# A change to a kernel

A Trainium2 kernel in raw Bass. Each change is traced through the code before it is run; then its result is given, and at the end why.

## The inputs

From the reference program:

~~~python
D_MODEL = 1024
BATCH = 1
SEQ = 256
DEPTH = 2
HEAD_DIM = 64
MIX_WIDTH = D_MODEL
MOBA_HEADS = 6
MLSTM_HEADS = 4
SWA_Q_HEADS = 6
SWA_KV_HEADS = 2
MOBA_WIDTH = MOBA_HEADS * HEAD_DIM
MLSTM_WIDTH = MLSTM_HEADS * HEAD_DIM
SWA_Q_WIDTH = SWA_Q_HEADS * HEAD_DIM
SWA_KV_WIDTH = SWA_KV_HEADS * HEAD_DIM
MOBA_BLOCK = 256
MOBA_TOPK = 3
MOBA_Q_CHUNK = 64
MLSTM_CHUNK = 64
CONV_WIDTH = 4
SWA_WINDOW = 128
ROPE_THETA = 10000.0
D_FF = 4 * D_MODEL
NORM_EPS = 1e-6
IN_SPLITS = (MOBA_WIDTH, MOBA_WIDTH, MOBA_WIDTH, SWA_Q_WIDTH, SWA_KV_WIDTH, SWA_KV_WIDTH, 2 * MLSTM_WIDTH, MLSTM_WIDTH, MLSTM_WIDTH, MLSTM_HEADS, MLSTM_HEADS)
IN_WIDTH = sum(IN_SPLITS)
RET_HEADS = D_MODEL // 128
RET_QK_DIM = 64
RET_V_DIM = 128
RET_QK = RET_HEADS * RET_QK_DIM
RET_V = RET_HEADS * RET_V_DIM
CHUNK = 128
ROPE_BASE = 10000.0
POOL_WINDOWS = (2, 4, 8, 16)
POOL_GROUPS = len(POOL_WINDOWS)
POOL_DIM = D_MODEL // 2
POOL_GROUP_DIM = POOL_DIM // POOL_GROUPS
N_BRANCH = 2
N_MOD = 6
def setup_inputs(seed=0):
    out = dict(first_inputs(seed))
    for name, value in second_inputs(seed + 1).items():
        if name != "x":
            out[name + "_2"] = value
    return out
def setup_inputs(seed=0):
    import zlib
    import numpy as np
    out = dict(_drawn_inputs(seed))
    spreads = {}
    factors = {'conv_b': 4.173,
     'igate_b': 35.783,
     'mlstm_norm': 4.624,
     'moba_q_norm': 8.0,
     'moba_k_norm': 8.0,
     'swa_q_norm': 8.0,
     'swa_k_norm': 8.0,
     'swa_sinks': 3.728,
     'b_ada_2': 8.0,
     'norm1_2': 8.0,
     'pool_scale_2': 6.306,
     'norm2_2': 8.0,
     'final_norm_2': 8.151}
    for name, (base, spread) in spreads.items():
        noise = np.random.default_rng([zlib.crc32(name.encode()), seed]).standard_normal(out[name].shape)
        drawn = base * np.exp(spread * noise) if base else spread * noise
        out[name] = __import__('jax').numpy.asarray(drawn.astype(out[name].dtype))
    for name, factor in factors.items():
        out[name] = (out[name] * factor).astype(out[name].dtype)
    return out
~~~

## The kernel

This version passes the check below. Parts that the changes do not touch are left out, as marked.

~~~python
from contextlib import ExitStack
import concourse.bass as bass
from concourse import mybir
F32 = mybir.dt.float32
F32R = mybir.dt.float32r
ACT = mybir.ActivationFunctionType
ALU = mybir.AluOpType
AX = mybir.AxisListType.X
ds = bass.ds
P = 128
D = 1024
S = 256
KT = D // P
LAYERS = 2
SLOTS = 4
EPS = 1e-6
HD = 64
# ... lines 18 to 20 left out
A_UNITS = A_PROJ + A_OUT + A_UP + A_DOWN // 4
# ... lines 22 to 29 left out
B_UNITS = B_PROJ + B_RET + B_POOL + B_OUT + B_FFN + B_FFO // 4
B_Q, B_K, B_V, B_G, B_PIN, B_ARET, B_APOOL = 0, 4, 8, 16, 24, 28, 36
FFO_PARTS = (6, 6, 5, 5)
FFO_AT = (0, 6, 12, 17)
# ... lines 34 to 43 left out
def shape_constants():
# ... lines 45 to 57 left out
    ang = t.astype(f)[None, :] * inv[p % (HD // 2)][:, None]
# ... lines 59 to 66 left out
    for h in range(4):
        c[h, K_SEL + h * P:K_SEL + (h + 1) * P] = 1.0
        c[h, K_PAIR + h * HD:K_PAIR + (h + 1) * HD] = 1.0
# ... lines 70 to 78 left out
        self.eng, self.sem, self.base, self.n = eng, sem, base, 0
# ... lines 80 to 85 left out
    def link(self, ins):
        self.wait(self.done(ins))
def program(nc, consts, x, ln1, w_in, conv_w, conv_b, igate_b, fgate_b, mlstm_norm, moba_q_norm, moba_k_norm,
# ... lines 89 to 92 left out
    with ctx:
        def sb(name, shape, dt=F32, stack=ctx):
            return stack.enter_context(nc.sbuf_tensor(name, shape, dt))
        def sem(name):
            return ctx.enter_context(nc.semaphore(name))
# ... lines 98 to 104 left out
        y_hi = sb("y_hi", [P, KT, S], F32R)
        y_lo = sb("y_lo", [P, KT, S], F32R)
# ... lines 107 to 115 left out
        lgate = sb("lgate", [4, 2])
        ones4 = sb("ones4", [4, S])
        sinkrow = sb("sinkrow", [1, 12])
        sink = sb("sink", [P, 12])
# ... lines 120 to 125 stand in the diff
        ssq = sb("ssq", [P, S])
        spare = sb("spare", [P, 2])
        wgrp = sb("wgrp", [P, LAYERS * 4, P])
        with ExitStack() as first:
# ... lines 130 to 149 left out
        with ExitStack() as mix_a:
# ... lines 151 to 162 left out
            rv = sb("rv", [P, 2, 512], F32, mix_a)
            rr = sb("rr", [P, 2, 512], F32, mix_a)
            r_tmp = sb("r_tmp", [P, 512], F32, mix_a)
            st_mx = sb("st_mx", [P, 2, 2], F32, mix_a)
            st_nb = sb("st_nb", [P, 2, 2], F32, mix_a)
            st_den = sb("st_den", [P, 2, 2], F32, mix_a)
            st_es = sb("st_es", [P, 2, 2], F32, mix_a)
            st_rec = sb("st_rec", [P, 2, 2], F32, mix_a)
# ... lines 171 to 174 left out
            marg = sb("marg", [P, 2, 384], F32, mix_a)
            mw = sb("mw", [P, 2, 384], F32, mix_a)
        with ExitStack() as mix_b:
            projb = sb("projb", [P, 44, S], F32, mix_b)
            vtokb = sb("vtokb", [P, 4, 4, P], F32, mix_b)
# ... lines 180 to 185 stand in the diff
        blk = con[:, K_BLK:K_BLK + P]
        rotm = con[:, K_ROT:K_ROT + P]
        swpm = con[:, K_SWP:K_SWP + P]
        cos = con[:, K_COS:K_COS + S]
# ... lines 190 to 192 left out
        acc = ctx.enter_context(nc.psum_tensor("acc", [P, SLOTS, 512], F32))
        mx = ctx.enter_context(nc.psum_tensor("mx", [P, 4, 512], F32))
# ... lines 195 to 197 left out
        slab_used = sem("slab_used")
        acc_free = sem("acc_free")
# ... lines 200 to 226 left out
        chain_a = sem("chain_a")
        chain_b = sem("chain_b")
        chain_up = sem("chain_up")
        chain_ffn = sem("chain_ffn")
        chain_ret = sem("chain_ret")
# ... lines 232 to 238 stand in the diff
        f_abs = sem("f_abs"); f_ln = sem("f_ln"); f_M = sem("f_M"); f_G = sem("f_G"); f_E = sem("f_E")
        f_bc = sem("f_bc"); f_bcsb = sem("f_bcsb"); f_uc = sem("f_uc"); f_ucsb = sem("f_ucsb")
        f_exp = sem("f_exp"); ml_v = sem("ml_v"); ml_ln = sem("ml_ln"); ml_rs = sem("ml_rs")
# ... lines 242 to 248 stand in the diff
        b_rot = sem("b_rot"); b_rope = sem("b_rope"); b_vt = sem("b_vt"); b_vsb = sem("b_vsb")
        b_s = sem("b_s"); b_p = sem("b_p"); b_ret = sem("b_ret"); b_sq = sem("b_sq"); b_ss = sem("b_ss")
        b_r = sem("b_r"); b_y = sem("b_y"); b_gx = sem("b_gx"); b_ax = sem("b_ax")
        b_pool = sem("b_pool"); b_grp = sem("b_grp"); b_z = sem("b_z"); b_mrg = sem("b_mrg")
# ... lines 253 to 260 left out
        def _(sp):
# ... lines 262 to 280 left out
            for n, v in enumerate((moba_q_norm, moba_k_norm, swa_q_norm, swa_k_norm)):
                for half in range(2):
                    sp.dma_start(rows[100 + 2 * n:102 + 2 * n, 1, half * HD:(half + 1) * HD], v).then_inc(s_rows, 16)
# ... lines 284 to 341 left out
        def _(pool):
            nc.gpsimd.memset(raw[:, 0:2], 0.0).then_inc(lo_ready, SLOTS)
            nc.gpsimd.memset(ada_acc[:, 0, 2:4], 0.0).then_inc(slab_used, SLOTS)
            nc.gpsimd.memset(ada_acc[:, 0, 6:8], 0.0).then_inc(ada_sum, 2)
            nc.gpsimd.memset(ada_acc[:, 0, 8:10], 0.0).then_inc(g_used, 2)
# ... lines 347 to 359 left out
        def _(act):
            def split(Q, js=(0, 1, 2, 3), kts=(KT,) * 4):
                for j in js:
                    act.wait_ge(landed[j], Q * 16 + 16)
                    act.wait_ge(slab_used, Q * 4 + j + 1)
                    nc.scalar.activation(w_hi[:, j, 0:kts[j]], raw[:, j, 0:kts[j]], ACT.Copy).then_inc(hi_ready, 1)
            def norm_squares(v, x0):
                for kt in range(KT):
# ... lines 368 to 370 left out
                    nc.scalar.activation(tmp4[:, kt % 4], xT[:, kt], ACT.Square).then_inc(n_sq, 1)
                act.wait_ge(n_var, v + 1)
                rsqrt_seed(rstd[:], var[:], n_ln, n_rs, v)
            def norm_scaled(v, x0, ready, gain, early, late):
                def hi(kt):
# ... lines 376 to 378 left out
                    nc.scalar.activation(h_hi[:, kt, 0:S], xT[:, kt], ACT.Copy, scale=gain(kt)).then_inc(n_hi, 1)
                def square(kt):
                    if kt >= 4:
                        act.wait_ge(n_acc, v * KT + kt - 3)
                    nc.scalar.activation(tmp4[:, kt % 4], xT[:, kt], ACT.Square).then_inc(n_sq, 1)
# ... lines 384 to 394 left out
                rsqrt_seed(rstd[:], var[:], n_ln, n_rs, v)
            def rsqrt_seed(r, x, ln_done, done, n):
                nc.scalar.activation(r, x, ACT.Ln).then_inc(ln_done, 1)
                act.wait_ge(ln_done, n + 1)
                nc.scalar.activation(r, r, ACT.Exp, scale=-0.5).then_inc(done, 1)
# ... lines 400 to 408 left out
            with act.Fori(0, LAYERS) as l:
                q0 = l * A_QUADS
                u0 = l * A_UNITS + KT
                def split_one(i):
                    split(q0 + i // 4, (i % 4,))
                def values(b):
                    act.wait_ge(v_t, l * 3 + b + 1)
                    nc.scalar.activation(vtok[:, b].rearrange("p a n -> p (a n)"), mx[:, 3 if b else 2], ACT.Copy).then_inc(v_sb, 1)
                def head_square(g):
                    act.wait_ge(acc_free, u0 + (12, 14, 16, 21, 23)[g])
                    if g == 0:
                        act.wait_ge(ml_ss, l + 1)
                    if g >= 2:
                        act.wait_ge(qk_ss, l * 5 + g - 1)
# ... lines 423 to 432 stand in the diff
                        act.wait_ge(ml_nd, l * 4 + h - 1)
                    nc.scalar.activation(mw[:, h % 2], marg[:, h % 2], ACT.Exp, scale=-1.0).then_inc(ml_w, 1)
                norm_scaled(l * 2, l * A_UNITS, (nxa_ready, l + 1), lambda k: nx_a[:, k:k + 1], lambda: split(q0, (0, 1, 2)),
# ... lines 436 to 439 left out
                nc.scalar.activation(g_e[:], g_a[:], ACT.Exp).then_inc(f_exp, 1)
                act.wait_ge(f_exp, l + 1)
                nc.scalar.activation(g_a[:], g_e[:], ACT.Ln, bias=1.0).then_inc(f_ln, 1)
# ... lines 443 to 445 left out
                nc.scalar.activation(g_E[:], g_G[:], ACT.Exp, scale=-1.0).then_inc(f_E, 1)
                split_one(9)
                for n in range(2):
                    act.wait_ge(f_bc, l * 3 + n + 1)
                    nc.scalar.activation(mbc[:, 2 * n:2 * n + 2].rearrange("p h t -> p (h t)"), mx[:, 1 + n],
                                         ACT.Copy).then_inc(f_bcsb, 1)
                split_one(10)
                act.wait_ge(f_bc, l * 3 + 3)
                nc.scalar.activation(ebc, mx[:, 0], ACT.Copy).then_inc(f_bcsb, 1)
# ... lines 455 to 457 left out
                act.wait_ge(acc_free, u0 + 8)
# ... lines 459 to 472 left out
                nc.scalar.activation(sqq[:, 0], mh, ACT.Square).then_inc(ml_sq, 1)
                split_one(19)
                act.wait_ge(ml_v, l + 1)
                rsqrt_seed(rr[:, 0], rv[:, 0], ml_ln, ml_rs, l)
# ... lines 477 to 497 left out
                nc.scalar.activation(skswap[:], mx[:, 3, 0:S], ACT.Copy).then_inc(swp_sb, 1)
                def exps(h):
                    i = h % 2
                    act.wait_ge(at_nb, l * 12 + h + 1)
# ... lines 502 to 524 stand in the diff
                    for j in range(4):
                        split(q0 + 9 + it, (j,))
                        act.wait_ge(acc_free, u0 + 32 + it * 4 + j + 1)
                        nc.scalar.activation(u_hi[:, ds(it * 4 + j, 1)], tmp4[:, j % 2].unsqueeze(1), ACT.Square).then_inc(u_hi_ready, 1)
                with act.Fori(17, A_QUADS) as q:
                    split(q0 + q)
            with act.Fori(0, LAYERS) as l:
                q0 = l * B_QUADS + LAYERS * A_QUADS
                u0 = l * B_UNITS + LAYERS * A_UNITS + KT
# ... lines 534 to 539 left out
                def values(g):
                    act.wait_ge(b_vt, l * 4 + g + 1)
                    nc.scalar.activation(vtokb[:, g].rearrange("p a n -> p (a n)"), mx[:, 2 + g % 2], ACT.Copy).then_inc(b_vsb, 1)
# ... lines 543 to 551 left out
                for q in range(4):
# ... lines 553 to 555 left out
                    nc.scalar.activation(sqb[:], mx[:, 2], ACT.Square).then_inc(b_sq, 1)
# ... lines 557 to 559 left out
                    rsqrt_seed(rb[:], bv[:], b_ln, b_rs, l * 4 + q)
                    if q == 0:
                        act.wait_ge(acc_free, u0 + 24)
# ... lines 563 to 569 left out
                act.wait_ge(acc_free, u0 + B_PROJ)
# ... lines 571 to 577 left out
                norm_scaled(l * 2 + 5, u0 + 56, (g_ready, l + LAYERS + 1), lambda k: lv[:, 16 + k:17 + k],
                            lambda: split(q0 + 16, (0, 1)), lambda: split(q0 + 16, (2, 3)))
                nc.scalar.preload_act_table(ACT.Silu)
                with act.Fori(0, 11) as it:
                    for i in range(2):
                        act.wait_ge(g_scaled, l * 22 + it * 2 + i + 1)
                        nc.scalar.activation(tmp4[:, i], tmp4[:, i], ACT.Silu, bias=shift_w[:, 2 * i:2 * i + 1]).then_inc(g_exp, 1)
                        split(q0 + 17 + it, (2 * i, 2 * i + 1))
                with act.Fori(28, B_QUADS) as q:
                    split(q0 + q, kts=FFO_PARTS)
# ... lines 588 to 590 left out
        def _(dve):
            V = nc.vector
            def refine(c, r, x, t, wait=True):
                c.link(V.tensor_tensor(t, r, r, ALU.mult))
                c.link(V.scalar_tensor_tensor(t, t, -0.5, x, ALU.mult, ALU.mult))
                m = c.done(V.scalar_tensor_tensor(r, t, 1.5, r, ALU.add, ALU.mult))
                if wait:
                    c.wait(m)
            def norm_rstd(c, v, wait=True):
                for k in range(KT):
                    dve.wait_ge(n_sq, v * KT + k + 1)
                    if k:
                        dve.wait_ge(n_acc, v * KT + k)
                        V.tensor_tensor(ssq[:], ssq[:], tmp4[:, k % 4], ALU.add).then_inc(n_acc, 1)
# ... lines 605 to 607 left out
                V.tensor_scalar(var[:], mx[:, 0, 0:S], D * EPS, None, ALU.add).then_inc(n_var, 1)
                dve.wait_ge(n_rs, v + 1)
                refine(c, rstd[:], var[:], rs_tmp[:], wait)
# ... lines 611 to 621 left out
            def ada_products(l, a, slot, turn):
# ... lines 623 to 626 left out
                for k in range(1, KT):
                    ins = V.scalar_tensor_tensor(ada_acc[:, slot], ada[:, slot, k], cact[:, k:k + 1], ada_acc[:, slot],
                                                 ALU.mult, ALU.add)
# ... lines 630 to 633 left out
            def ada_columns(l, a, slot):
                e = l * ADA + a
                dve.wait_ge(ada_col, e + 1)
                V.tensor_tensor(modT[:, ds(e * 2, 2)], mx[:, 3, 2 * slot:2 * slot + 2],
# ... lines 638 to 643 stand in the diff
                V.tensor_copy(xT[:, 2 * b:2 * b + 2].rearrange("p k t -> p (k t)"), mx[:, b]).then_inc(acc_free, 2)
            dve.wait_ge(boot_t, 5)
            boot.link(V.tensor_copy(vecT[:], acc[:, 0, 0:VECS]))
            boot.link(V.tensor_scalar(vecT[:, 0:V_C], vecT[:, 0:V_C], float(D) ** 0.5, None, ALU.mult))
            boot.link(V.tensor_scalar(vecT[:, V_MLN:VECS], vecT[:, V_MLN:VECS], float(HD) ** 0.5, None, ALU.mult))
            V.tensor_copy(nx_a[:], vecT[:, V_LN1:V_LN1 + KT]).then_inc(nxa_ready, 1)
            dve.wait_ge(boot_t, 6)
            boot.link(V.tensor_copy(sink[:], acc[:, 1, 0:12]))
            dve.wait_ge(boot_a, 1)
            dve.wait_ge(s_small, 48)
            with dve.Fori(0, LAYERS) as l:
# ... lines 655 to 662 left out
                c.done(V.tensor_copy(lsink[:], sink[:, ds(l * 6, 6)]))
# ... lines 664 to 666 left out
                u0 = l * A_UNITS + KT
                def to_sbuf(*slabs):
                    for i in slabs:
                        dve.wait_ge(slab_used, (q0 + i // 4) * 4 + i % 4 + 1 + SLOTS)
                        if i < 2:
                            V.tensor_tensor((gi, gf)[i][:], acc[0:4, i, 0:S], rstd[0:4], ALU.mult).then_inc(acc_free, 1)
                        else:
                            V.tensor_tensor(proj[:, A_ORDER[i]], acc[:, i % 4, 0:S], rstd[:], ALU.mult).then_inc(acc_free, 1)
                def convolve(j):
                    for k in range(4):
                        src = proj[:, C_XQK + k]
                        w = lambda tap: lv[:, 20 + tap * 4 + k:21 + tap * 4 + k]
                        if j == 0:
                            marks[k] = c.done(V.tensor_scalar(cv[:, k], src, w(3), lv[:, 16 + k:17 + k], ALU.mult, ALU.add))
                        else:
                            c.wait(marks[k])
                            ins = V.scalar_tensor_tensor(cv[:, k, j:], src[:, 0:S - j], w(3 - j), cv[:, k, j:],
                                                         ALU.mult, ALU.add)
                            if j < 3 or k < 3:
                                marks[k] = c.done(ins)
                            else:
                                ins.then_inc(cv_ready, 1)
                                dve.wait_ge(cv_ready, l + 1)
                groups = QK_GROUPS
# ... lines 691 to 703 stand in the diff
                                                     ALU.mult, ALU.mult)
                    ins.then_inc(qk_n, 1)
                    dve.wait_ge(qk_n, l * 5 + g + 1)
                def rope(g):
                    pair = proj[:, groups[g]:groups[g] + 2]
                    dve.wait_ge(qk_n, l * 5 + g + 1)
# ... lines 710 to 713 left out
                    V.tensor_tensor(pair, pair, rot[:].rearrange("p (c t) -> p c t", c=2), ALU.add).then_inc(qk_rope, 1)
                    dve.wait_ge(qk_rope, l * 5 + g + 1)
                def arguments(h):
# ... lines 717 to 720 left out
                    V.scalar_tensor_tensor(marg[:, i, 0:S], mbc[:, h], nucol[:, h:h + 1], con[:, K_MT:K_MT + S],
                                           ALU.add, ALU.add)
                    V.scalar_tensor_tensor(marg[:, i, S:384], mbc[:, h, P:S], nucol[:, 4 + h:5 + h], con[:, K_MT:K_MT + P],
                                           ALU.add, ALU.add).then_inc(ml_arg, 1)
                    dve.wait_ge(ml_arg, l * 4 + h + 1)
                def weigh(h):
                    dve.wait_ge(ml_s, l * 4 + h + 1)
                    dve.wait_ge(ml_w, l * 4 + h + 1)
                    V.scalar_tensor_tensor(mw[:, h % 2], mx[:, h % 2, 0:384], HD ** -0.5, mw[:, h % 2],
# ... lines 730 to 732 left out
                to_sbuf(0, 1)
                dve.wait_ge(acc_free, u0 + 2)
                c.done(V.tensor_scalar(gi[:], gi[:], lgate[:, 0:1], None, ALU.add))
                c.link(V.tensor_scalar(gf[:], gf[:], lgate[:, 1:2], None, ALU.add))
                V.scalar_tensor_tensor(g_a[:], gf[:], -1.0, gf[:], ALU.mult, ALU.min).then_inc(f_abs, 1)
                dve.wait_ge(f_abs, l + 1)
                to_sbuf(2)
                dve.wait_ge(f_ln, l + 1)
                c.link(V.scalar_tensor_tensor(gf[:], gf[:], 0.0, g_a[:], ALU.min, ALU.subtract))
                c.link(V.tensor_tensor_scan(g_F[:], ones4[:], gf[:], 0.0, ALU.mult, ALU.add))
# ... lines 743 to 745 left out
                V.tensor_tensor(g_G[:], g_F[:], g_M[:], ALU.add).then_inc(f_G, 1)
                dve.wait_ge(f_G, l + 1)
                to_sbuf(3, 4, 5)
                V.tensor_copy(nx_a[:], vecT[:, ds(l * KT + V_LN1 + KT, KT)]).then_inc(nxa_ready, 1)
                c.done(V.scalar_tensor_tensor(nx[:, 0:KT], modT[:, KT:2 * KT], 1.0, vecT[:, V_N1:V_N1 + KT], ALU.add, ALU.mult))
                V.tensor_copy(nx[:, KT:], modT[:, 0:KT]).then_inc(nx_ready, 1)
                dve.wait_ge(acc_free, u0 + 6)
# ... lines 753 to 755 left out
                to_sbuf(6)
                convolve(2)
                to_sbuf(7)
# ... lines 759 to 764 left out
                to_sbuf(8, 9)
                weigh(0)
                to_sbuf(10)
                arguments(2)
                weigh(1)
                to_sbuf(11)
# ... lines 771 to 773 left out
                to_sbuf(12)
                dve.wait_ge(ml_nd, l * 4 + 4)
                dve.wait_ge(f_bcsb, l * 3 + 3)
                c.link(V.scalar_tensor_tensor(r_tmp[:], mx[:, 3], -1.0, ebc, ALU.mult, ALU.max))
                c.link(V.tensor_tensor(r_tmp[:], mx[:, 3], r_tmp[:], ALU.max))
                to_sbuf(13)
                c.link(V.reciprocal(r_tmp[:], r_tmp[:]))
                to_sbuf(14)
                c.link(V.tensor_tensor(mh, mx[:, 2], r_tmp[:], ALU.mult))
# ... lines 783 to 786 left out
                to_sbuf(15)
                dve.wait_ge(ml_ss, l + 1)
                V.tensor_scalar(rv[:, 0], mx[:, 0], HD * EPS, None, ALU.add).then_inc(ml_v, 1)
                dve.wait_ge(ml_v, l + 1)
                to_sbuf(16)
                dve.wait_ge(ml_rs, l + 1)
                refine(c, rr[:, 0], rv[:, 0], r_tmp[:])
                for k in range(2):
                    c.link(V.scalar_tensor_tensor(mh[:, k * S:(k + 1) * S], mh[:, k * S:(k + 1) * S], lv[:, 36 + k:37 + k],
                                                  rr[:, 0, k * S:(k + 1) * S], ALU.mult, ALU.mult))
                mh2 = mh.rearrange("p (c t) -> p c t", c=2)
# ... lines 798 to 817 stand in the diff
                rope(3)
                rope(4)
                def maxima(h):
# ... lines 821 to 823 left out
                    if h >= 2:
                        dve.wait_ge(at_e, l * 12 + h - 1)
                    V.tensor_tensor(sm[:, i], mx[:, i, 0:384], con[:, mask:mask + 384], ALU.add).then_inc(at_m, 1)
                    dve.wait_ge(at_m, l * 12 + h + 1)
                    c.done(V.tensor_reduce(st_mx[:, i, 0:1], sm[:, i, 0:P], AX, ALU.max))
                    c.link(V.tensor_reduce(st_mx[:, i, 1:2], sm[:, i, P:384], AX, ALU.max))
                    if h >= 6:
                        ins = V.tensor_scalar(st_nb[:, i], st_mx[:, i], -HD ** -0.5, lnegsink[:, h - 6:h - 5], ALU.mult, ALU.min)
                    else:
                        ins = V.tensor_scalar(st_nb[:, i], st_mx[:, i], -HD ** -0.5, None, ALU.mult)
                    ins.then_inc(at_nb, 1)
                    dve.wait_ge(at_nb, l * 12 + h + 1)
# ... lines 836 to 852 stand in the diff
                maxima(1)
                for h in range(12):
                    probabilities(h)
# ... lines 856 to 862 left out
                dve.wait_ge(slab_used, (q0 + 7) * 4 + 4 + SLOTS)
                for k in range(KT):
                    V.tensor_tensor(xT[:, k], acc[:, k // 2, k % 2 * S:(k % 2 + 1) * S], xT[:, k], ALU.add).then_inc(acc_free, 1)
                norm_scaled(l * 2 + 1, lambda k: lv[:, 8 + k:9 + k])
                with dve.Fori(0, 4) as it:
                    for half in range(2):
                        a = it * 2 + half
                        def low(j):
# ... lines 871 to 873 left out
                            V.tensor_tensor(u_lo[:, ds(unit, 1)], tmp4[:, 2 + j % 2:3 + j % 2], u_hi[:, ds(unit, 1)].bitcast(F32),
                                            ALU.subtract).then_inc(u_ready, 1)
                        ada_products(l, a, half, it)
                        for j in range(4):
                            i = j % 2
                            unit = it * 8 + half * 4 + j
                            dve.wait_ge(slab_used, (q0 + 8) * 4 + unit + 1 + SLOTS)
                            if j == 0:
                                dve.wait_ge(chain_n, l * 6 + 6)
                            V.scalar_tensor_tensor(tmp4[:, i], acc[:, j, 0:S], 0.0, rstd[:], ALU.max, ALU.mult).then_inc(acc_free, 1)
                            if j >= 1:
                                low(j - 1)
                            dve.wait_ge(acc_free, u0 + 32 + unit + 1)
# ... lines 887 to 889 left out
                with dve.Fori(0, 2) as it:
                    for n in range(4):
# ... lines 892 to 896 left out
                        dve.wait_ge(slab_used, (q0 + 16 + it * 4 + n) * 4 + 4 + SLOTS)
                        V.tensor_tensor(xT[:, k], acc[:, n, 0:S].unsqueeze(1), xT[:, k], ALU.add).then_inc(acc_free, 1)
# ... lines 899 to 902 left out
            with dve.Fori(0, LAYERS) as l:
                c = Chain(dve, chain_b, l * CHAIN_B)
                q0 = l * B_QUADS + LAYERS * A_QUADS
                u0 = l * B_UNITS + LAYERS * A_UNITS + KT
                dve.wait_ge(acc_free, u0)
# ... lines 908 to 911 left out
                V.scalar_tensor_tensor(lv[:, 16:24], lm[:, 32:40], 1.0, vecT[:, ds(l * 8 + V_N2, 8)], ALU.add, ALU.mult).then_inc(g_ready, 1)
                def unit_out(to, i, j):
                    V.tensor_copy(shift_w[:, j:j + 1], acc[:, j, S:S + 1])
                    V.tensor_tensor(to, acc[:, j, 0:S].unsqueeze(1), rstd[:].unsqueeze(1), ALU.mult).then_inc(chain_ev, 1)
                    dve.wait_ge(chain_ev, l * B_PROJ + i + 1)
                    V.tensor_scalar(to, to, shift_w[:, j:j + 1], None, ALU.add).then_inc(acc_free, 1)
                with dve.Fori(0, 4) as it:
                    for j in range(4):
                        if j == 0:
                            dve.wait_ge(chain_n, l * 8 + 16)
                        dve.wait_ge(slab_used, (q0 + it) * 4 + j + 1 + SLOTS)
                        unit_out(projb[:, ds(it * 4 + j, 1)], it * 4 + j, j)
                def to_sbuf(*chunks):
                    for i in chunks:
                        dve.wait_ge(slab_used, (q0 + i // 4) * 4 + i % 4 + 1 + SLOTS)
                        unit_out(projb[:, i:i + 1], i, i % 4)
                dve.wait_ge(acc_free, u0 + 16)
                def rope2(g):
# ... lines 930 to 934 left out
                    V.tensor_tensor(pair, pair, r3, ALU.add).then_inc(b_rope, 1)
# ... lines 936 to 945 left out
                def mean_squares(q):
                    dve.wait_ge(b_ss, l * 4 + q + 1)
                    V.tensor_scalar(bv[:], mx[:, 3], 1.0 / P, EPS, ALU.mult, ALU.add).then_inc(b_r, 1)
                    dve.wait_ge(b_r, l * 4 + q + 1)
                def gated(q):
                    g2 = projb[:, B_G + 2 * q:B_G + 2 * q + 2].rearrange("p c t -> p (c t)")
                    dve.wait_ge(b_rs, l * 4 + q + 1)
                    refine(c, rb[:], bv[:], b_tmp[:])
                    c.link(V.tensor_tensor(rb[:], mx[:, 2], rb[:], ALU.mult))
                    dve.wait_ge(b_gx, l + 1)
                    c.link(V.tensor_tensor(rb[:], rb[:], g2, ALU.mult))
                    r3 = rb[:].rearrange("p (c t) -> p c t", c=2)
                    c.link(V.tensor_copy(y_hi[:, 2 * q:2 * q + 2], r3))
                    V.tensor_tensor(y_lo[:, 2 * q:2 * q + 2], r3, y_hi[:, 2 * q:2 * q + 2].bitcast(F32),
                                    ALU.subtract).then_inc(b_y, 1)
                    dve.wait_ge(b_y, l * 4 + q + 1)
                def pooled(g):
                    src = projb[:, B_PIN + g]
                    c.link(V.tensor_copy(pad[:, 0, 16:], src))
                    for n in range(g + 1):
                        a, b = n % 2, 1 - n % 2
                        step = 1 << n
                        c.link(V.tensor_tensor(pad[:, b, 16:], pad[:, a, 16:], pad[:, a, 16 - step:16 + S - step], ALU.add))
# ... lines 969 to 977 left out
                to_sbuf(16)
                rope2(2)
                to_sbuf(17)
                rope2(3)
                to_sbuf(18)
                decayed(0)
                decayed(1)
                to_sbuf(19, 20)
                for q in range(4):
                    mean_squares(q)
                    to_sbuf(21 + 4 * q, 22 + 4 * q)
# ... lines 989 to 997 stand in the diff
                        pooled(2 * q - 4)
                        pooled(2 * q - 3)
                to_sbuf(*range(37, 44))
# ... lines 1001 to 1008 left out
                with dve.Fori(0, 2) as it:
                    for j in range(4):
                        k = ds(it * 4 + j + B_ARET, 1)
                        dve.wait_ge(b_ax, l * 2 + 1)
                        dve.wait_ge(slab_used, (q0 + 11 + it) * 4 + j + 1 + SLOTS)
                        V.tensor_tensor(projb[:, k], acc[:, j, 0:S].unsqueeze(1), projb[:, k], ALU.mult).then_inc(acc_free, 1)
                for j in range(4):
# ... lines 1016 to 1019 left out
                    dve.wait_ge(slab_used, (q0 + 13) * 4 + j + 1 + SLOTS)
                    V.tensor_tensor(ap2, acc[:, j].rearrange("p (c t) -> p c t", c=2), ap2, ALU.mult).then_inc(acc_free, 1)
                    dve.wait_ge(acc_free, u0 + B_PROJ + B_RET + j + 1)
                    e.link(V.tensor_tensor(ap2, ap2, ar2, ALU.add))
                    e.link(V.tensor_copy(y_hi[:, 2 * j:2 * j + 2], ap2))
                    V.tensor_tensor(y_lo[:, 2 * j:2 * j + 2], ap2, y_hi[:, 2 * j:2 * j + 2].bitcast(F32),
                                    ALU.subtract).then_inc(b_mrg, 1)
                    dve.wait_ge(b_mrg, l * 4 + j + 1)
                for j in range(8):
                    dve.wait_ge(slab_used, (q0 + 14) * 4 + j + 1 + SLOTS)
                    V.scalar_tensor_tensor(xT[:, j], acc[:, j % 4, 0:S], lm[:, 16 + j:17 + j], xT[:, j], ALU.mult,
                                           ALU.add).then_inc(acc_free, 1)
                dve.wait_ge(g_ready, l + LAYERS + 1)
                norm_scaled(l * 2 + 5, lambda k: lv[:, 16 + k:17 + k], lm[:, 24:32])
                with dve.Fori(0, 11) as it:
                    for i in range(2):
# ... lines 1036 to 1041 left out
                        dve.wait_ge(slab_used, (q0 + 16 + it) * 4 + 2 * i + 1 + SLOTS)
                        V.tensor_copy(shift_w[:, 2 * i:2 * i + 1], acc[:, 2 * i, S:S + 1])
                        V.tensor_tensor(gate, acc[:, 2 * i, 0:S], rstd[:], ALU.mult).then_inc(g_scaled, 1)
                        dve.wait_ge(slab_used, (q0 + 16 + it) * 4 + 2 * i + 2 + SLOTS)
                        V.tensor_copy(shift_w[:, 2 * i + 1:2 * i + 2], acc[:, 2 * i + 1, S:S + 1])
                        e.link(V.tensor_tensor(up, acc[:, 2 * i + 1, 0:S], rstd[:], ALU.mult))
                        dve.wait_ge(g_exp, l * 22 + unit + 1)
                        V.scalar_tensor_tensor(up, up, shift_w[:, 2 * i + 1:2 * i + 2], gate, ALU.add, ALU.mult).then_inc(acc_free, 2)
                        dve.wait_ge(acc_free, u0 + 64 + unit * 2 + 2)
                        e.link(V.tensor_copy(u_hi[:, to], tmp4[:, 2 + i:3 + i]))
                        V.tensor_tensor(u_lo[:, to], tmp4[:, 2 + i:3 + i], u_hi[:, to].bitcast(F32),
                                        ALU.subtract).then_inc(g_used, 1)
                c = Chain(dve, chain_nx, l)
                c.done(V.scalar_tensor_tensor(nx[:, 0:KT], modT[:, ds(l * MOD + MOD + KT, KT)], 1.0,
                                              vecT[:, ds(l * KT + V_N1 + KT, KT)], ALU.add, ALU.mult))
                V.tensor_copy(nx[:, KT:], modT[:, ds(l * MOD + MOD, KT)]).then_inc(nx_ready, 1)
                for n in range(8):
                    dve.wait_ge(slab_used, (q0 + 27 + n) * 4 + 4 + SLOTS)
                    V.scalar_tensor_tensor(xT[:, n], acc[:, n % 4, 0:S], lm[:, 40 + n:41 + n], xT[:, n], ALU.mult,
                                           ALU.add).then_inc(acc_free, 1)
# ... lines 1062 to 1065 left out
            for b in range(4):
                dve.wait_ge(fin_t, b + 1)
                V.tensor_copy(raw[:, b // 2, b % 2 * 4:(b % 2 + 1) * 4].rearrange("p k n -> p (k n)"), acc[:, b]).then_inc(fin_sb, 1)
        @block.tensor
        def _(pe):
# ... lines 1071 to 1073 left out
            def slab(Q, j, rhs_hi, rhs_lo, outp, first=True, last=True, kts=KT, lhs=None, before=None):
                pe.wait_ge(lo_ready, Q * 4 + j + 1 + SLOTS)
                for k in range(kts):
                    if before:
                        before(k)
                    wh, wl = (w_hi[:, j, k], w_lo[:, j, k]) if lhs is None else lhs(k)
                    mm(outp, wh, rhs_hi(k), start=first and k == 0, stop=False)
                    mm(outp, wh, rhs_lo(k), start=False, stop=False)
                    ins = mm(outp, wl, rhs_hi(k), start=False, stop=last and k == kts - 1)
                return ins
# ... lines 1084 to 1086 left out
            def dense(q, n, rhs, unit0, ready, width=S):
                with pe.Fori(0, n) as it:
                    pe.wait_ge(*ready)
                    for j in range(4):
                        pe.wait_ge(acc_free, unit0 + it * 4 + j + 1)
                        slab(q + it, j, lambda k: rhs[0][:, k], lambda k: rhs[1][:, k], acc[:, j, 0:width]).then_inc(slab_used, 1)
# ... lines 1093 to 1109 left out
            nc.tensor.transpose(acc[:, 0, P:VECS], rows[0:VECS - P, 1], con[0:VECS - P, K_ID:K_ID + VECS - P]).then_inc(boot_t, 1)
            pe.wait_ge(s_small, 48)
            mm(acc[:, 1, 0:12], one[0:1, :], sinkrow[:], start=True, stop=True).then_inc(boot_t, 1)
            pe.wait_ge(boot_v, 4)
            with pe.Fori(0, LAYERS) as l:
                q0 = l * A_QUADS
                u0 = l * A_UNITS + KT - SLOTS
                def project(*slabs):
                    for i in slabs:
                        pe.wait_ge(acc_free, u0 + i + 1)
                        slab(q0 + i // 4, i % 4, h_hi_of, h_lo_of, acc[:, i % 4, 0:S],
                             before=(lambda k: pe.wait_ge(h_ready, l * 16 + k + 1)) if i == 0 else None).then_inc(slab_used, 1)
                def values(b):
                    pe.wait_ge(acc_free, u0 + SLOTS + (10, 18, 24)[b])
                    if b == 0:
                        pe.wait_ge(f_bcsb, l * 3 + 2)
                    if b == 1:
                        pe.wait_ge(ml_y, l + 1)
# ... lines 1128 to 1135 left out
                def sums(g):
                    pe.wait_ge(qk_sq, l * 5 + g + 1)
                    if g >= 1:
                        pe.wait_ge(qk_r, l * 5 + g)
                    else:
                        pe.wait_ge(ml_v, l + 1)
                    mm(mx[:, 0], blk, sqq[:, g % 2], start=True, stop=True).then_inc(qk_ss, 1)
                def partners(g):
                    pe.wait_ge(qk_n, l * 5 + g + 1)
# ... lines 1145 to 1230 left out
                def out_slab(w, half):
                    k = W_ORDER[w]
                    pe.wait_ge(lo_ready, (q0 + 6) * 4 + w + 1 + SLOTS)
                    if w == 0:
                        pe.wait_ge(ml_y, l + 1)
                        pe.wait_ge(acc_free, u0 + A_PROJ + SLOTS)
                    if w >= 2:
                        pe.wait_ge(at_y, l * 12 + 2 * (w - 1))
                    for n in range(4 * half, 4 * half + 4):
                        o = acc[:, n // 2, n % 2 * S:(n % 2 + 1) * S]
                        mm(o, w_hi[:, w % 4, n], y_hi[:, k], start=w == 0 and n % 2 == 0, stop=False)
                        mm(o, w_hi[:, w % 4, n], y_lo[:, k], start=False, stop=False)
                        ins = mm(o, w_lo[:, w % 4, n], y_hi[:, k], start=False, stop=w == KT - 1 and n % 2 == 1)
                    if half:
                        ins.then_inc(slab_used, 1)
                def at_scores(h):
                    i, b = h % 2, h % 2 * HD
# ... lines 1248 to 1251 left out
                    if h < 6:
                        q, key = proj[b:b + HD, C_MQ + h // 2], proj[b:b + HD, C_MK + h // 2]
                    else:
                        g = h - 6
                        q = proj[b:b + HD, C_SQ + g // 2]
                        key = proj[b:b + HD, C_SK] if g // 3 * HD == b else skswap[b:b + HD]
# ... lines 1258 to 1262 left out
                for h in range(12):
                    i, b = h % 2, h % 2 * HD
# ... lines 1265 to 1267 left out
                    if h >= 1:
                        pe.wait_ge(at_pt, l * 12 + h)
                    else:
                        pe.wait_ge(swp_sb, l + 1)
                    for n, a in enumerate((0, P, 2 * P)):
                        ins = nc.tensor.transpose(mx[:, 2, a:a + P], pr[:, i, a:a + P], ident)
                    ins.then_inc(at_t, 1)
                    out_slab((h + 1) // 2, (h + 1) % 2)
                    pe.wait_ge(at_pt, l * 12 + h + 1)
                    if h >= 2:
                        pe.wait_ge(at_y, l * 12 + h - 1)
                    if h < 6:
                        v = lambda t: vtok[:, 1 + h // 4, 2 * (h // 2 % 2) + t, b:b + HD]
                    else:
                        v = lambda t: vtok[:, 2, 2 + t, (h - 6) // 3 * HD:(h - 6) // 3 * HD + HD]
                    mm(mx[b:b + HD, 3, 0:S], v(0), pT[:, i, 0:S], start=True, stop=False)
                    mm(mx[b:b + HD, 3, P:S], v(1), pT[:, i, S:384], start=False, stop=True).then_inc(at_o, 1)
# ... lines 1285 to 1287 left out
                def up(it, half, first=False):
                    for j in range(4):
                        pe.wait_ge(acc_free, u0 + 32 + it * 8 + half * 4 + j + 1)
                        slab(q0 + 8 + it * 2 + half, j, h_hi_of, h_lo_of, acc[:, j, 0:S],
                             before=(lambda k: pe.wait_ge(h_ready, l * 16 + KT + k + 1)) if first and j == 0 else None).then_inc(slab_used, 1)
                        if first and j == 1:
                            norm_sum(l * 2 + 1)
                    ada_partitions(l, it * 2 + half, half)
                up(0, 0, True)
                up(0, 1)
                with pe.Fori(1, 4) as it:
# ... lines 1299 to 1308 stand in the diff
                                ada_partitions(l, it * 8 + 8 + 2 * n + j // 2, j // 2)
            with pe.Fori(0, LAYERS) as l:
                q0 = l * B_QUADS + LAYERS * A_QUADS
                u0 = l * B_UNITS + LAYERS * A_UNITS + KT - SLOTS
                def project(*chunks):
                    for i in chunks:
                        pe.wait_ge(acc_free, u0 + i + 1)
                        slab(q0 + i // 4, i % 4, lambda k: h_hi[:, k], lambda k: h_lo[:, k], acc[:, i % 4, 0:S + 2],
                             before=(lambda k: pe.wait_ge(h_ready, l * 16 + 32 + k + 1)) if i == 0 else None).then_inc(slab_used, 1)
# ... lines 1318 to 1320 left out
                dense(q0 + 1, 3, (h_hi, h_lo), u0 + 4, (h_ready, l * 16 + 32 + KT), S + 2)
# ... lines 1322 to 1334 left out
                def ret_scores(h):
                    k, b = h // 2, h % 2 * HD
                    if h >= 2:
                        pe.wait_ge(b_p, l * 8 + h - 1)
                    for a, t, n in ((0, 0, S), (S, P, P)):
                        ins = mm(mx[:, h % 2, a:a + n], projb[b:b + HD, B_K + k, t:t + P], projb[b:b + HD, B_Q + k, t:t + n],
# ... lines 1341 to 1355 left out
                pe.wait_ge(acc_free, u0 + SLOTS + 8)
# ... lines 1357 to 1359 left out
                pe.wait_ge(acc_free, u0 + SLOTS + 16)
# ... lines 1361 to 1391 left out
                dense(q0 + 11, 2, (y_hi, y_lo), u0 + 44, (b_y, l * 4 + 4))
                pe.wait_ge(b_z, l * 4 + 4)
                for j in range(4):
                    pe.wait_ge(acc_free, u0 + 52 + j + 1)
                    flat = [w[:, j].rearrange("p k n -> p (k n)") for w in (w_hi, w_lo)]
                    for n in range(2):
# ... lines 1398 to 1404 stand in the diff
                         before=(lambda k: pe.wait_ge(h_ready, l * 16 + 32 + KT + k + 1)) if j == 0 else None).then_inc(slab_used, 1)
                    if j == 1:
# ... lines 1407 to 1416 stand in the diff
            pe.wait_ge(acc_free, LAYERS * (A_UNITS + B_UNITS) + KT)
            pe.wait_ge(fin_h, KT)
            for b in range(4):
                for n in range(4):
                    kt, t = 4 * (b % 2) + n, b // 2
                    ins = nc.tensor.transpose(acc[:, b, n * P:(n + 1) * P], hf[:, kt, t * P:(t + 1) * P], ident)
# ... lines 1423 to 1440 left out
~~~

## The check

Each version is built for the chip and then run in the instruction-level simulator with its race detector on. The run must end, and the outputs must be finite and agree with the reference within bounds. A version can fail by a data race, a semaphore race, a deadlock, NaN or inf, wrong values, a read of memory that it has not written, or a refusal by the build. The simulator fills memory that was never written with NaN and refuses most reads of bytes that still belong to an earlier tile.

## Change 1, to the kernel above

~~~diff
--- before.py
+++ after.py
@@ -120,6 +120,7 @@
         lsink = sb("lsink", [P, 6])
         lnegsink = sb("lnegsink", [P, 6])
         cact = sb("cact", [P, KT])
+        head_eps = sb("head_eps", [P, 1])
         rstd = sb("rstd", [P, S])
         var = sb("var", [P, S])
         rs_tmp = sb("rs_tmp", [P, S])
@@ -180,6 +181,7 @@
         sm, pr = marg, mw
         pT = sqq[:, :, 0:384]
         rot = r_tmp
+        seed2 = [t[:].rearrange("p a b -> p (a b)")[:, 0:512] for t in (marg, mw)]
         ebc, mh = rv[:, 1], rr[:, 1]
         one = con[:, K_ONE:K_ONE + P]
         ident = con[:, K_ID:K_ID + P]
@@ -232,7 +234,7 @@
         chain_pool = sem("chain_pool")
         chain_ada = sem("chain_ada")
         v_t = sem("v_t"); v_sb = sem("v_sb")
-        qk_sq = sem("qk_sq"); qk_ss = sem("qk_ss"); qk_r = sem("qk_r"); qk_ln = sem("qk_ln"); qk_s = sem("qk_s"); qk_n = sem("qk_n")
+        qk_sq = sem("qk_sq"); qk_ss = sem("qk_ss"); qk_r = sem("qk_r"); qk_ln = sem("qk_ln"); qk_s = sem("qk_s"); qk_e = sem("qk_e"); qk_n = sem("qk_n")
         qk_rot = sem("qk_rot"); qk_rope = sem("qk_rope")
         swp_t = sem("swp_t"); swp_sb = sem("swp_sb")
         cv_ready = sem("cv_ready"); cv_silu = sem("cv_silu")
@@ -242,7 +244,7 @@
         ml_s = sem("ml_s"); ml_arg = sem("ml_arg"); ml_w = sem("ml_w"); ml_p = sem("ml_p"); ml_nd = sem("ml_nd")
         ml_xo = sem("ml_xo"); ml_h = sem("ml_h"); ml_sq = sem("ml_sq"); ml_ss = sem("ml_ss"); ml_y = sem("ml_y")
         at_s = sem("at_s"); at_m = sem("at_m"); at_nb = sem("at_nb"); at_e = sem("at_e"); at_p = sem("at_p")
-        at_t = sem("at_t"); at_pt = sem("at_pt"); at_o = sem("at_o"); at_y = sem("at_y")
+        at_t = sem("at_t"); at_pt = sem("at_pt"); at_o = sem("at_o"); at_y = sem("at_y"); at_hi = sem("at_hi")
         b_ln = sem("b_ln"); b_rs = sem("b_rs")
         g_used = sem("g_used")
         u_ready = sem("u_ready")
@@ -423,10 +425,16 @@
                     nc.scalar.activation(sqq[:, g % 2], proj[:, QK_GROUPS[g]:QK_GROUPS[g] + 2].rearrange("p c t -> p (c t)"),
                                          ACT.Square).then_inc(qk_sq, 1)
                 def head_seed(g):
-                    act.wait_ge(qk_r, l * 5 + g + 1)
+                    act.wait_ge(qk_ss, l * 5 + g + 1)
                     if g >= 2:
                         act.wait_ge(qk_n, l * 5 + g - 1)
-                    rsqrt_seed(rr[:, g % 2], rv[:, g % 2], qk_ln, qk_s, l * 5 + g)
+                    if g == 0:
+                        act.wait_ge(ml_y, l + 1)
+                    nc.scalar.activation(rv[:, g % 2], mx[:, 0], ACT.Identity, bias=head_eps[:]).then_inc(qk_r, 1)
+                    act.wait_ge(qk_r, l * 5 + g + 1)
+                    rsqrt_seed(rr[:, g % 2], rv[:, g % 2], qk_ln, qk_e, l * 5 + g)
+                    act.wait_ge(qk_e, l * 5 + g + 1)
+                    nc.scalar.activation(seed2[g % 2], rr[:, g % 2], ACT.Square).then_inc(qk_s, 1)
                 def weights(h):
                     act.wait_ge(ml_arg, l * 4 + h + 1)
                     if h >= 2:
@@ -502,23 +510,29 @@
                     if h >= 2:
                         act.wait_ge(at_t, l * 12 + h - 1)
                     for t, (a, b) in enumerate(((0, P), (P, 3 * P))):
-                        nc.scalar.activation(pr[:, i, a:b], sm[:, i, a:b], ACT.Exp, bias=st_nb[:, i, t:t + 1],
+                        ins = nc.scalar.activation(pr[:, i, a:b], sm[:, i, a:b], ACT.Exp, bias=st_nb[:, i, t:t + 1],
                                              scale=HD ** -0.5, accum_out=st_den[:, i, t:t + 1])
                     if h >= 6:
-                        nc.scalar.activation(st_es[:, i], st_nb[:, i], ACT.Exp,
-                                             bias=lsink[:, h - 6:h - 5]).then_inc(at_e, 1)
-                    else:
-                        nc.scalar.activation(st_es[:, i], lsink[:, 0:2], ACT.Copy, scale=0.0).then_inc(at_e, 1)
+                        ins = nc.scalar.activation(st_es[:, i], st_nb[:, i], ACT.Exp, bias=lsink[:, h - 6:h - 5])
+                    ins.then_inc(at_e, 1)
                 exps(0)
+                def output_hi(h):
+                    k = h // 2 if h < 6 else 5 + (h - 6) // 2
+                    b = h % 2 * HD
+                    act.wait_ge(at_o, l * 12 + h + 1)
+                    nc.scalar.activation(y_hi[b:b + HD, k], mx[b:b + HD, 3, 0:S], ACT.Copy).then_inc(at_hi, 1)
                 for h in range(12):
                     if h + 1 < 12:
                         exps(h + 1)
+                    if h >= 1:
+                        output_hi(h - 1)
                     act.wait_ge(at_t, l * 12 + h + 1)
                     if h >= 2:
                         act.wait_ge(at_o, l * 12 + h - 1)
                     nc.scalar.activation(pT[:, h % 2], mx[:, 2, 0:384], ACT.Copy).then_inc(at_pt, 1)
                     if h in (2, 3, 5, 7, 9, 11):
                         split_one((28, 29, 30, 31, 32, 33)[(2, 3, 5, 7, 9, 11).index(h)])
+                output_hi(11)
                 norm_scaled(l * 2 + 1, u0 + A_PROJ, (g_ready, l + 1), lambda k: lv[:, 8 + k:9 + k], lambda: split_one(34),
                             lambda: split_one(35))
                 with act.Fori(0, 8) as it:
@@ -638,6 +652,7 @@
                                 vecT[:, ds(e * 2 + V_BADA, 2)], ALU.add).then_inc(ada_out, 1)
             boot = Chain(dve, boot_v, 0)
             V.memset(ones4[:], 1.0)
+            V.memset(head_eps[:], HD * EPS)
             V.memset(modT[:], 0.0)
             for b in range(4):
                 dve.wait_ge(boot_t, b + 1)
@@ -691,13 +706,11 @@
                 def gain_of(chunk):
                     n = 0 if chunk < C_MK else 1 if chunk < C_MV else 2 if chunk < C_SK else 3
                     return lv[:, 38 + n:39 + n]
-                def head_squares(g):
-                    dve.wait_ge(qk_ss, l * 5 + g + 1)
-                    V.tensor_scalar(rv[:, g % 2], mx[:, 0], HD * EPS, None, ALU.add).then_inc(qk_r, 1)
-                    dve.wait_ge(qk_r, l * 5 + g + 1)
                 def head_norm(g):
                     dve.wait_ge(qk_s, l * 5 + g + 1)
-                    refine(c, rr[:, g % 2], rv[:, g % 2], r_tmp[:])
+                    r, r2 = rr[:, g % 2], seed2[g % 2]
+                    c.link(V.scalar_tensor_tensor(r2, r2, -0.5, rv[:, g % 2], ALU.mult, ALU.mult))
+                    c.link(V.scalar_tensor_tensor(r, r2, 1.5, r, ALU.add, ALU.mult))
                     for i in range(2):
                         ch = groups[g] + i
                         ins = V.scalar_tensor_tensor(proj[:, ch], proj[:, ch], gain_of(ch), rr[:, g % 2, i * S:(i + 1) * S],
@@ -798,20 +811,15 @@
                 c.link(V.tensor_copy(y_hi[:, 3:5], mh2))
                 V.tensor_tensor(y_lo[:, 3:5], mh2, y_hi[:, 3:5].bitcast(F32), ALU.subtract).then_inc(ml_y, 1)
                 dve.wait_ge(ml_y, l + 1)
-                head_squares(0)
                 to_sbuf(17)
-                head_squares(1)
                 head_norm(0)
                 to_sbuf(18, 19)
-                head_squares(2)
                 head_norm(1)
                 rope(0)
                 to_sbuf(20, 21)
-                head_squares(3)
                 head_norm(2)
                 rope(1)
                 to_sbuf(22, 23)
-                head_squares(4)
                 head_norm(3)
                 rope(2)
                 head_norm(4)
@@ -836,17 +844,17 @@
                 def probabilities(h):
                     i = h % 2
                     dve.wait_ge(at_e, l * 12 + h + 1)
-                    c.link(V.tensor_tensor(st_rec[:, i], st_den[:, i], st_es[:, i], ALU.add))
-                    c.link(V.reciprocal(st_rec[:, i], st_rec[:, i]))
+                    if h >= 6:
+                        c.link(V.tensor_tensor(st_den[:, i], st_den[:, i], st_es[:, i], ALU.add))
+                    c.link(V.reciprocal(st_rec[:, i], st_den[:, i]))
                     V.tensor_scalar(pr[:, i, 0:P], pr[:, i, 0:P], st_rec[:, i, 0:1], None, ALU.mult)
                     V.tensor_scalar(pr[:, i, P:384], pr[:, i, P:384], st_rec[:, i, 1:2], None, ALU.mult).then_inc(at_p, 1)
                     dve.wait_ge(at_p, l * 12 + h + 1)
                 def outputs(h):
                     k = h // 2 if h < 6 else 5 + (h - 6) // 2
                     b = h % 2 * HD
-                    dve.wait_ge(at_o, l * 12 + h + 1)
+                    dve.wait_ge(at_hi, l * 12 + h + 1)
                     o = mx[b:b + HD, 3, 0:S]
-                    c.link(V.tensor_copy(y_hi[b:b + HD, k], o))
                     V.tensor_tensor(y_lo[b:b + HD, k], o, y_hi[b:b + HD, k].bitcast(F32), ALU.subtract).then_inc(at_y, 1)
                     dve.wait_ge(at_y, l * 12 + h + 1)
                 maxima(0)
@@ -989,9 +997,13 @@
                     if q + 1 < 4:
                         decayed(2 * q + 2)
                         decayed(2 * q + 3)
-                    to_sbuf(23 + 4 * q)
-                    gated(q)
-                    to_sbuf(24 + 4 * q)
+                    if q == 0:
+                        to_sbuf(23)
+                        gated(q)
+                        to_sbuf(24)
+                    else:
+                        gated(q)
+                        to_sbuf(23 + 4 * q, 24 + 4 * q)
                     if q >= 2:
                         if q == 2:
                             dve.wait_ge(acc_free, u0 + B_PIN + 4)
@@ -1299,10 +1311,10 @@
                     up(it, 0)
                     up(it, 1)
                 with pe.Fori(0, 2) as it:
-                    pe.wait_ge(u_ready, l * 32 + 32)
                     for n in range(4):
                         pe.wait_ge(acc_free, u0 + 64 + it * 4 + n + 1)
                         for j in range(4):
+                            pe.wait_ge(u_ready, l * 32 + (j + 1) * KT)
                             slab(q0 + 16 + it * 4 + n, j, lambda k: u_hi[:, j * KT + k], lambda k: u_lo[:, j * KT + k],
                                  acc[:, n, 0:S], j == 0, j == 3).then_inc(slab_used, 1)
                             if j % 2:
@@ -1398,7 +1410,10 @@
                         ins = slab(q0 + 13, j, h_hi_of, h_lo_of, acc[:, j, n * S:(n + 1) * S], kts=4,
                                    lhs=lambda k: [f[:, k * 256 + n * P:k * 256 + (n + 1) * P] for f in flat])
                     ins.then_inc(slab_used, 1)
-                dense(q0 + 14, 2, (y_hi, y_lo), u0 + 56, (b_mrg, l * 4 + 4))
+                for j in range(8):
+                    pe.wait_ge(acc_free, u0 + 56 + j + 1)
+                    slab(q0 + 14 + j // 4, j % 4, lambda k: y_hi[:, k], lambda k: y_lo[:, k], acc[:, j % 4, 0:S],
+                         before=(lambda k: pe.wait_ge(b_mrg, l * 4 + k // 2 + 1)) if j == 0 else None).then_inc(slab_used, 1)
                 for j in range(4):
                     pe.wait_ge(acc_free, u0 + 64 + j + 1)
                     slab(q0 + 16, j, lambda k: h_hi[:, k], lambda k: h_lo[:, k], acc[:, j, 0:S + 2],
@@ -1407,10 +1422,10 @@
                         norm_sum(l * 2 + 5)
                 dense(q0 + 17, 10, (h_hi, h_lo), u0 + 68, (h_ready, l * 16 + 32 + 2 * KT), S + 2)
                 with pe.Fori(0, 2) as it:
-                    pe.wait_ge(g_used, l * 22 + 22 + 2)
                     for n in range(4):
                         pe.wait_ge(acc_free, u0 + 108 + it * 4 + n + 1)
                         for j in range(4):
+                            pe.wait_ge(g_used, l * 22 + FFO_AT[j] + FFO_PARTS[j] + 2)
                             slab(q0 + 27 + it * 4 + n, j, lambda k: u_hi[:, FFO_AT[j] + k], lambda k: u_lo[:, FFO_AT[j] + k],
                                  acc[:, n, 0:S], j == 0, j == 3, kts=FFO_PARTS[j]).then_inc(slab_used, 1)
             norm_sum(8)
~~~

### Trace

1. Hunks in order.
- `head_eps` [P,1] is added.
- `seed2` is added: two 512-column views over `marg` and `mw`.
- Semaphores `qk_e` and `at_hi` are added.
- `head_seed`: ScalarE now makes `rv` from `mx[:, 0]`, then the seed, then its square.
- `exps`: the `st_es` zero write for h < 6 goes, and `at_e` moves to the last instruction.
- `output_hi`: ScalarE writes `y_hi` from `mx[:, 3]`.
- `head_eps` is memset on VectorE at boot.
- `head_squares` goes; `head_norm` is shortened.
- Five calls of `head_squares` go.
- `probabilities` and `outputs` are adapted.
- The layer-B `to_sbuf(23 + 4 * q)` moves behind `gated(q)` for q >= 1.
- The `u_ready` wait is split by j; the `dense` over `y_hi` becomes eight slabs with `b_mrg` waits by k; the `g_used` wait is split by j.

2. `head_eps`. It is written by `V.memset(head_eps[:], HD * EPS)` before the boot chain. ScalarE reads it first in `head_seed(0)`, after `act.wait_ge(ml_y, l + 1)`. That increment sits on a much later VectorE instruction of the strict-FIFO queue. Written and ordered. The bias is a [P,1] SBUF operand, which the Trainium skill's ScalarE page allows, and a ScalarE read of PSUM is legal. Growth is 4 bytes per partition before padding.

3. `seed2` aliasing. `marg` is [P,2,384], so the flat view has 768 columns and 0:512 is inside.
- Does `head_seed(0)` overwrite a live `marg`? Its readers are the ScalarE exponentials in `weights`. `weigh(h)` waits `ml_w`, and `ml_nd` l*4+4 follows on VectorE before `ml_y`. Closed by the `ml_y` wait.
- Does `head_seed(1)` overwrite `mw` while TensorE reads it? VectorE passed `dve.wait_ge(ml_nd, l * 4 + 4)` before `ml_y`, and `head_seed(1)` follows `head_seed(0)`'s wait. Closed.
- `rv[:, 1]` is `ebc` and `rr[:, 1]` is `mh`. Their last VectorE reads precede the `ml_y` increment, so that wait covers them too.
- Reuse: g = 2 waits `qk_n` l*5+1, g = 4 waits l*5+3. These mean `head_norm(0)` and `head_norm(2)` are complete, freeing rv, rr and seed2 index 0.
- Later, `maxima(0)` writes `sm` on VectorE after `head_norm(4)`; `exps` writes `pr` after `at_nb`, also later than `head_norm(3)`. No overlap.

4. Seed chain within ScalarE. Identity increments `qk_r`, which is waited; Ln increments `qk_ln`, waited; Exp increments `qk_e`, waited; Square increments `qk_s`. Each same-engine read-after-write has its wait. VectorE waits `qk_s` l*5+g+1, which follows all of them. The result (r²·-0.5·x + 1.5)·r is `refine`'s formula, so values agree.

5. PSUM bank `mx[:, 0]`. `sums(g)` waits `qk_r` l*5+g before overwriting. That count now comes from the ScalarE read itself, so the bank is free exactly when read. `sums(0)` still waits `ml_v`.

6. Can `qk_r` on ScalarE close a cycle? `sums(1)` needs `qk_r` 1 from `head_seed(0)`, which needs `qk_ss` 1 and `ml_y`. `head_square(3)` needs `sums(1)` and acc_free 21. VectorE frees slab 20 only after `head_norm(1)`, so `head_seed(1)` must already precede `head_square(3)` on ScalarE. Likewise acc_free 23 puts `head_seed(2)` before `head_square(4)`. So no seed can be queued behind a square that depends on its own `qk_r`. The ScalarE splits between them stand on lines left out; the printed lines show no cycle.

7. Chain counts. `head_norm` loses one increment five times, `probabilities` one for h = 0..5, `outputs` one for twelve heads: 5 + 6 + 12 = 23 fewer on `c` per layer. Is the second layer's base then wrong? The layer-A constructor, its constant and the end of the loop are left out. `Chain` counts itself in `self.n`, so a top-up at the loop end is possible, but it is not printed. The diff changes no constant; this is left as a residual risk, not a finding.

8. `exps` and `probabilities`. For h < 6, `at_e` rides on the second Exp, whose accumulator fills `st_den[:, i, 1]`; the first Exp is ahead in the FIFO. `st_es` is read only for h >= 6, where it is written. The in-place `st_den` add is linked before the reciprocal. Reuse at h+2 waits `at_t` h+1; those transposes consume the probabilities that VectorE finished after reading `st_den`. Ordered.

9. `output_hi`. It waits `at_o` h+1, reads `mx[b:b+HD, 3]` and increments `at_hi`; VectorE then reads the same quadrants and `y_hi`, so the two engines do not collide there. TensorE's next head writes the other 64 partitions, and the one after, head h+2, waits `at_y` h+1. `out_slab` waits `at_y`, which now implies `at_hi`.
Trip h = 0: exps(1), then pT. h = 1: exps(2), output_hi(0) needing `at_o` 1, which needs `at_pt` 1 from the previous trip. h = 11: output_hi(10), pT, the split, then output_hi(11). TensorE at h needs `at_y` h-1, that is output_hi(h-2), queued in trip h-1. `split_one(33)` at h = 11 needs the w = 5 slab, whose `at_y` 8 comes from earlier trips. No cycle in the printed waits; VectorE's place for `outputs` is left out.

10. Layer-B reorder. q = 0 keeps slab 23 before `gated(0)`: ScalarE's gate work waits acc_free u0+24, and `gated` waits `b_gx`. For q = 1, `gated(1)` reads projb 18 and 19, long evacuated. Slabs up to 26 are free, so TensorE can issue up to slab 30 meanwhile. At q = 2, acc_free B_PIN+4 = 28 is met by slab 27, freed in trip 1. q = 3 ends with 35 and 36, then `range(37, 44)`. Order and counts remain in sequence; the ScalarE splits in this loop are left out.

11. `u_ready`. It rises once per unit in order, so (j+1)*8 = 8, 16, 24, 32 covers `u_hi[j*8 .. j*8+7]`. ScalarE's splits in that loop reach q0+16 and need only up slabs, all issued earlier by TensorE. Closed.

12. `g_used`. Sums are 6, 12, 17, 22, plus the 2 set at boot; unit order matches `FFO_AT`. For slot n = 0, acc_free reaches unit 105, met by the paired increment giving 106. Closed.

13. `b_mrg`. For k = 0, 1 the wait is 1; for k = 6, 7 it is 4, matching `y_hi[:, 2j:2j+2]`. Only j = 0 needs them, since TensorE waits in order. `acc_free` u0+56+j+1 and `slab_used` counts match the old `dense`. VectorE writes columns disjoint from those already released.

14. Weighing. No printed access is unordered and no new operand is illegal. The riskiest new access is the ScalarE Square into `marg`/`mw`, closed by `act.wait_ge(ml_y, l + 1)` and the `qk_n` wait. What remains is unseen: the chain constant and the ScalarE split order, either of which would show as a hang. The forecast is a pass.

Verdict before the run: it passes the check (chance of passing: 77 in 100).

### Result

The version passed the check.

## Why change 1 passed

A near version failed with a data race:

~~~text
RaceCondition: Single-core race (core 0)
WRITE(rv) without proper synchronization with prior op READ(rv) which is DVE instruction #109, but this WRITE is only synchronized with DVE instructions through #106.
Prior Instruction I-3192 : DVE TensorScalarPtr wait:S[chain_a]>=R[DVE_tmp_3189] out=[dt.float32@r_tmp_set:[[512, 128], [1, 512]]] in=[dt.float32@r_tmp_set:[[512, 128], [1, 512]], -0.5, dt.float32@rv_set:[[1024, 128], [1, 512]]] op0=AluOpType.mult reverse0=False op1=AluOpType.mult reverse1=False apply_transpose=False is_tensor_scalar_addr=False is_scalar_tensor_tensor=True is_tensor_tensor_scan=False negate_second_output=False  update:S[chain_a]++1
[cut]
~~~

From that version to this one:

~~~diff
--- before.py
+++ after.py
@@ -429,4 +429,6 @@
                     if g >= 2:
                         act.wait_ge(qk_n, l * 5 + g - 1)
+                    if g == 0:
+                        act.wait_ge(ml_y, l + 1)
                     nc.scalar.activation(rv[:, g % 2], mx[:, 0], ACT.Identity, bias=head_eps[:]).then_inc(qk_r, 1)
                     act.wait_ge(qk_r, l * 5 + g + 1)
~~~

The weakest point is that `head_seed` moves the write of `rv` from VectorE to ScalarE. Before, `head_squares(0)` wrote `rv[:, 0]` on VectorE, after `dve.wait_ge(ml_y, l + 1)`. The mLSTM step uses the same half: `refine(c, rr[:, 0], rv[:, 0], r_tmp[:])` reads it in its second instruction. ScalarE's `act.wait_ge(qk_ss, l * 5 + g + 1)` does not cover that read for g = 0, because `sums(0)` waits only for ScalarE's `qk_sq` and for `ml_v`, which VectorE raises when it makes `rv[:, 0]`, before `refine`.

The near version lacks `act.wait_ge(ml_y, l + 1)`. Its message names a read of `rv` by DVE #109, with -0.5, two multiplies, output `r_tmp` and an increment of `chain_a`: that is `refine`'s second line. The unnamed write is likely the ScalarE Identity. It is ordered only through #106, likely the `ml_v` instruction, with `to_sbuf(16)` and `refine`'s first product between.

`ml_y` is raised after `refine` and the last use of `mh`, so the added wait orders the write. The rule, a write must wait for the other engine's earlier read, comes from the message; the Trainium skill's architecture page says that engines synchronize only through semaphores.

On a chip. No chip run of this version is shown, and a pass in the simulator leaves that open.

The trace in hindsight. The forecast was right. Step 3 decided it by closing on the `ml_y` wait, but by a neighbouring pair: it tested `marg`, `mw`, `rv[:, 1]` and `rr[:, 1]`, and did not name `refine`'s read of `rv[:, 0]`, which the near run reports. Step 14 then ranked "the ScalarE Square into `marg`/`mw`" as riskiest; the run shows the Identity's target `rv` racing. Whether the Square alone would race is not run.

Step 7's recount holds: 5 + 6 + 12 = 23. The pass settles, in the simulator, its doubt about the unprinted chain constant, and the ScalarE split and `outputs` order that steps 6, 9 and 10 left to unseen lines.

To carry over. When a write to a reused buffer moves to another engine, find the last read of that same half by its former user, and check that a wait on the new engine reaches past that read and not only past the write before it.
